# A change to a kernel

A Trainium2 kernel in raw Bass. Each change is traced through the code before it is run; then its result is given, and at the end why.

## The inputs

From the reference program:

~~~python
D_MODEL = 1024
BATCH = 1
SEQ = 128
DEPTH = 2
DEC_BATCH = 1
DEC_SEQ = 512
PAST_LEN = 128
GRID_W = 64
ROPE_THETA = 10000.0
Q_BLOCK = 128
EPS = 1e-6
HEAD_DIM = 64
CHUNK = 128
A_GROUPS = 8
A_GROUP_DIM = 64
A_WIDTH = A_GROUPS * A_GROUP_DIM
B_HEADS = 8
B_KV_HEADS = 2
B_GROUP = B_HEADS // B_KV_HEADS
B_WIDTH = B_HEADS * HEAD_DIM
EV_IN = 2 * A_WIDTH + B_WIDTH + 2 * B_KV_HEADS * HEAD_DIM
EV_SPLITS = (A_WIDTH, 2 * A_WIDTH, 2 * A_WIDTH + B_WIDTH, 2 * A_WIDTH + B_WIDTH + B_KV_HEADS * HEAD_DIM)
EV_OUT = A_WIDTH + B_WIDTH
C_HEADS = 8
C_NOPE = 64
C_ROPE = 32
C_V = 64
C_Q_LORA = 256
C_KV_LORA = 128
C_WIDTH = C_HEADS * C_V
D_WIDTH = 512
D_CONV = 3
OD_IN = C_Q_LORA + C_KV_LORA + C_ROPE + 3 * D_WIDTH
OD_SPLITS = (C_Q_LORA, C_Q_LORA + C_KV_LORA, C_Q_LORA + C_KV_LORA + C_ROPE,
             C_Q_LORA + C_KV_LORA + C_ROPE + D_WIDTH, C_Q_LORA + C_KV_LORA + C_ROPE + 2 * D_WIDTH)
OD_OUT = C_WIDTH + D_WIDTH
N_EXPERTS = 16
EXPERT_FF = 512
~~~

## The kernel

This version passes the check below. Parts that the changes do not touch are left out, as marked.

~~~python
from contextlib import ExitStack
import numpy as np
import concourse.bass as bass
from concourse import mybir
F32 = mybir.dt.float32
F32R = mybir.dt.float32r
U32 = mybir.dt.uint32
ALU = mybir.AluOpType
ACT = mybir.ActivationFunctionType
AX = mybir.AxisListType
P = 128
D = 1024
KD = D // P
NL, NC = 512, 128
T = NL + NC
HT = T // 2
NT = T // P
LAYERS = 2
# ... lines 19 to 21 left out
EPS = 1e-6
# ... lines 23 to 25 left out
KEYS = P + T
E = 16
CAP_L, CAP_C = 2 * NL // E, 2 * NC // E
CAP = CAP_L + CAP_C
FF = 512
CTX_ROW, RANKED = 32, 32 + E
NH = NL // 2
TILE_AT = (0, 2, 1, 3, 4)
# ... lines 34 to 36 left out
LAT, CTX = slice(0, NL), slice(NL, T)
GROUPS = (LAT, CTX)
# ... lines 39 to 48 left out
LKEYS = P + NL
PAIRS = HEADS // 2
# ... lines 51 to 65 left out
MOD_AT = {"start": [2, 3, 0, 1], "qk": [4, 5], "first scores": [6, 7], (0, "out"): [8, 9, 10], (0, "rank"): [11, 12],
# ... lines 67 to 77 left out
class PsumPlan:
# ... lines 79 to 82 left out
    def add(self, name, banks, reader, in_order=True):
        assert name not in self.full, name
        self.order.append(name)
        self.full[name] = len(self.order)
        self.reader[name], self.banks[name] = reader, banks
        if in_order:
            self.frees(name)
    def frees(self, name):
        self.count[self.reader[name]] += 1
        self.freed[name] = self.count[self.reader[name]]
# ... lines 93 to 98 left out
    def before(self, name):
        at, found = self.full[name] - 1, []
# ... lines 101 to 107 left out
def plan_psum():
# ... lines 109 to 122 left out
    scale, shift = MOD_AT["start"][:2], MOD_AT["start"][2:]
# ... lines 124 to 128 left out
    for L in range(LAYERS):
# ... lines 130 to 186 left out
        for n in range(len(STEPS) + LAG[L] + 1):
            if n < len(STEPS):
                p.add((L, "S", n), [0, 1, 2, 3], "act")
            if L == 0 and 1 <= n <= len(MOD_AT["first scores"]):
                p.add(("mod turned", MOD_AT["first scores"][n - 1]), [2 * n + 3], "dve")
            if L == 0 and n < len(MOD_AT["first scores"]):
                p.add(("mod rows", MOD_AT["first scores"][n]), [2 * n + 4], "act")
# ... lines 194 to 200 left out
        for m in range(KD):
            p.add((L, "out", m), [2 * (m % 3), 2 * (m % 3) + 1], "dve")
            if m // 2 < len(under):
                p.add(("mod turned" if m % 2 else "mod rows", under[m // 2]), [6 + m % 2], "dve" if m % 2 else "act")
            if m == 0:
                p.add((L, "shift turned"), [7], "act")
            if m == 4:
# ... lines 208 to 220 stand in the diff
        p.add(("mod turned", ranked[0]), [4], "dve", in_order=False)
        p.add(("mod rows", ranked[1]), [7], "act")
        p.add(("mod turned", ranked[1]), [5], "dve", in_order=False)
        if L == LAYERS - 1:
            for t in range(NT):
                p.add(("x out", t), [(6, 0, 2)[t % 3], (7, 1, 3)[t % 3]], "act")
        p.add((L, "gates ctx"), [2], "act")
        p.add((L, "gates"), [1], "dve"), p.add((L, "mirrored"), [3], "dve")
        for c in ranked:
            p.frees(("mod turned", c))
# ... lines 231 to 236 left out
        for b in range(2):
            one((L, "moe", f"ctx{b}"), "dve")
# ... lines 239 to 246 left out
    def piece(key, src, split, used, place=None):
# ... lines 248 to 255 left out
    after = {"va": lambda m: ("va", m, 2), "kv": lambda m: "v", "ckv": lambda m: "kr", "cq": lambda m: ("cq", 1)}
    def chunk(c, places=(None, None)):
        Lc, j = divmod(c, MODS)
        for half in range(2):
# ... lines 260 to 266 left out
    for L in range(LAYERS):
# ... lines 268 to 272 left out
        for kind, at in IN[L]:
# ... lines 274 to 312 left out
def first(e):
    return e if isinstance(e, int) else e[1]
def piece_number(e, what, add=0):
# ... lines 316 to 320 left out
def trunk(nc, a, out):
    plan = plan_psum()
    stream, piece, split_piece = plan_weights(a)
    with ExitStack() as ctx:
        def sb(name, n, dt=F32, rows=P):
            return ctx.enter_context(nc.sbuf_tensor(name, [rows, n], dt))
        def sem(name):
            return ctx.enter_context(nc.semaphore(name))
        xT_ = sb("xT", KD * T)
        stage = sb("stage", SLOTS * PIECE)
# ... lines 331 to 337 stand in the diff
        bcol = sb("bcol", 96)
        sT_ = sb("sT", 2 * KD)
        sP_ = sb("sP", 32 * KD)
        mod_ = sb("mod", LAYERS * 48 * 2)
        amul_ = sb("amul", LAYERS * 2 * 2 * KD)
        mrow = sb("mrow", MODC)
        stat = sb("stat", 16)
        small = sb("small", 320)
        bs = small[0:8, P:2 * P]
        arena = sb("arena", 13568)
        psum = ctx.enter_context(nc.psum_tensor("psum", [P, 8, 512], F32))
# ... lines 349 to 356 left out
        ident, ones_d, blk64 = cst[:, C_ID:C_ID + P], cst[:, C_ONED:C_ONED + P], cst[:, C_BLK:C_BLK + P]
# ... lines 358 to 369 left out
        sq = [arena[:, T * s:T * s + T] for s in range(2)]
# ... lines 371 to 374 left out
        router = router_[:, :].rearrange("p (l k e) -> p l k e", l=LAYERS, k=KD)
        rstd = arena[:, 1280:1920]
        var = sq[1]
# ... lines 378 to 424 left out
        h_sum = [arena[:, at:at + T] for at in [9248 + T * k for k in range(6)] + [6144, 2048]]
        htok = [arena[:, at:at + D] for at in (0, 1024, 4096, 5120, 2688)]
        xs = [t[0:CAP, 1024 + D * s:1024 + D * s + D].bitcast(F32) for t in (h_hi_, h_lo_) for s in range(2)]
        ysb = [arena[0:CAP, 4096 + D * s:4096 + D * s + D] for s in range(2)]
        work, work_both, work_ctx = (arena[rows, 7584:7584 + NH] for rows in (slice(0, 2 * E), slice(0, RANKED), slice(CTX_ROW, RANKED)))
        mirror, lists = arena[0:CAP_L, 7872:7872 + CAP_L], arena[0:CAP_L, 7936:7936 + 4 * E]
        first_wins, index_step = arena[0:CAP_L, 8000:8000 + E], arena[0:CAP_L, 8016:8016 + E]
        sig, hid = arena[0:CAP, 8224:8224 + FF], arena[0:CAP, 8736:8736 + FF]
        aff, aff_e = v3(arena, 8224, NT, E), v3(arena, 8304, NT, E)
# ... lines 434 to 440 stand in the diff
        vals = arena[0:RANKED, 7168:7168 + CAP_L]
        idx = arena[0:RANKED, 7248:7248 + CAP_L].bitcast(U32)
        idxf = arena[0:RANKED, 7328:7328 + CAP_L]
        gates = arena[0:CAP, 7408:7408 + E]
        slots = arena[0:CAP, 7424:7424 + E].bitcast(U32)
        x_hi, x_lo = v3(h_hi_, 0, KD, CAP), v3(h_lo_, 0, KD, CAP)
# ... lines 447 to 455 left out
        xtok = v3(arena, 7552, NT, D)
# ... lines 457 to 462 left out
        gate_turned = small[0:2 * KD, 0:P]
        consts_in, rows_in, x_in, router_in, sel_in, zeroed, zero_out = (
            sem(n) for n in ("consts_in", "rows_in", "x_in", "router_in", "sel_in", "zeroed", "zero_out"))
        psum_full = sem("psum_full")
        freed = {"act": sem("freed_act"), "dve": sem("freed_dve")}
        stage_in = [sem(f"stage_in{s}") for s in range(PLACES)]
# ... lines 469 to 475 stand in the diff
        sq_ready, sq_used, sq_added, h_scaled, h_hi_ready, h_lo_ready = (
            sem(n) for n in ("sq_ready", "sq_used", "sq_added", "h_scaled", "h_hi_ready", "h_lo_ready"))
        proj_norm, head_root_ready = sem("proj_norm"), sem("head_root_ready")
        roped = sem("roped")
        k_swapped, perm_ready = sem("k_swapped"), sem("perm_ready")
        cat_hi, cat_lo = sem("cat_hi"), sem("cat_lo")
        o_hi = sem("o_hi")
        new_out = sem("new_out")
        s_max, s_norm = sem("s_max"), sem("s_norm")
        aff_exp, aff_done, topk_done = (sem(n) for n in ("aff_exp", "aff_done", "topk_done"))
        h_out = [sem(f"h_out{s}") for s in range(NT)]
        mirror_zeroed, mirror_ready = sem("mirror_zeroed"), sem("mirror_ready")
        ranked_ctx, modulated = sem("ranked_ctx"), sem("modulated")
        gate_turned_out, gate_rows_in, gain_rows_in, x_stored = (
            sem(n) for n in ("gate_turned_out", "gate_rows_in", "gain_rows_in", "x_stored"))
        acc_out_in = [sem(f"acc_out_in{t}") for t in range(NT)]
        x_added, x_squared, mean_ready, y_done, y_out = (sem(n) for n in ("x_added", "x_squared", "mean_ready", "y_done", "y_out"))
        gathered = [sem(f"gathered{s}") for s in range(AHEAD)]
        rows_full, rows_hi, rows_lo, silu_done, hid_ready, hidT_full, hidT_hi, hidT_lo, y_ready = (
            sem(n) for n in ("rows_full", "rows_hi", "rows_lo", "silu_done", "hid_ready", "hidT_full", "hidT_hi", "hidT_lo", "y_ready"))
        hid_step = sem("hid_step")
        scattered, acc_in = sem("scattered"), [sem(f"acc_in{b}") for b in range(2)]
        dve_step, squares_joined = sem("dve_step"), sem("squares_joined")
        token_numbers, one_hot_ready, last_added = (sem(n) for n in ("token_numbers", "one_hot_ready", "last_added"))
        def filled(eng, name):
            eng.wait_ge(psum_full, plan.full[name])
        def emptied(eng, name):
            eng.wait_ge(freed[plan.reader[name]], plan.freed[name])
        def bank(name, i=0):
            return psum[:, plan.banks[name][i], :]
        def pair(name, rows=P, n=T):
            b = plan.banks[name][0]
            return psum[0:rows, b:b + 2, :].rearrange("p b n -> p (b n)")[:, 0:n]
# ... lines 509 to 511 left out
        def halves(name, rows=P):
            b = plan.banks[name][0]
            return psum[0:rows, b:b + 2, 0:HT]
        def two(t):
            return t.rearrange("p (b n) -> p b n", b=2)
# ... lines 517 to 555 left out
        def _(sp):
# ... lines 557 to 569 left out
            for L in range(LAYERS):
# ... lines 571 to 582 left out
                def expert_piece(e, what):
                    m, half = piece_number(e, what), int(what[1])
# ... lines 585 to 589 left out
                    if m < SLOTS + len(lent_places):
# ... lines 591 to 594 left out
                        else:
                            filled(sp, (L, "h", NT - 1))
                            if n in OUT_PLACES and L == LAYERS - 1:
                                sp.wait_ge(x_stored, 16 * NT)
# ... lines 599 to 610 left out
                for t in range(NT):
                    sp.wait_ge(rows_shifted, NT * L + t + 1)
# ... lines 613 to 631 left out
            sp.wait_ge(y_out, 16 * NT)
        @block.gpsimd
        def _(pool):
            def add_squares(L, which):
                for k in range(1, KD - 1):
                    pool.wait_ge(sq_ready, SQUARES[L, which] + k + 1)
                    if k >= 2:
                        pool.wait_ge(sq_added, (KD - 2) * ADDED[L, which] + k - 1)
                    nc.gpsimd.tensor_tensor(rstd, rstd, sq[k % 2], ALU.add).then_inc(sq_added, 1)
# ... lines 641 to 647 left out
            pool.wait_ge(router_zeroed, 1)
# ... lines 649 to 657 left out
            def clear(L):
                pool.dma_start(acc_dram[L].rearrange("(p t) (b n) -> p (t b) n", p=P, b=2),
                               zeros.rearrange("p (o n) -> p o n", o=1).to_broadcast([P, 2 * NT, D // 2])).then_inc(zero_out, 16)
            for L in range(LAYERS):
# ... lines 662 to 719 left out
                def scatter(e):
                    pool.wait_ge(y_ready, E * L + e + 1)
                    if e == 0 and L == LAYERS - 1:
                        pool.wait_ge(x_stored, 16 * NT)
# ... lines 724 to 748 left out
        def _(pe):
            squared, added = [0], [0]
            def begin(name):
                for other in plan.before(name):
                    emptied(pe, other)
            def mm(o, w, x, first, last):
                return pe.matmul(o, w, x, start=first, stop=last, skip_group_check=True)
            def norm_sum(name, weights, k, tiles=KD, at=0):
                squared[0] += 1
                pe.wait_ge(sq_ready, squared[0])
                mm(bank(name, 0), weights, sq[(at + k) % 2][:, LAT], k == 0, k == tiles - 1)
                ins = mm(bank(name, 1)[:, 0:NC], weights, sq[(at + k) % 2][:, CTX], k == 0, k == tiles - 1)
                ins.then_inc(sq_used if k < tiles - 1 else psum_full, 1)
# ... lines 762 to 765 left out
            def norm_sum_of_two(name):
# ... lines 767 to 772 left out
                pe.wait_ge(sq_ready, squared[0])
                mm(bank(name, 0), ones_d, sq[(KD - 1) % 2][:, LAT], False, True)
                mm(bank(name, 1)[:, 0:NC], ones_d, sq[(KD - 1) % 2][:, CTX], False, True).then_inc(psum_full, 1)
            def head_sums(name):
                begin(name)
                for m in range(5):
                    squared[0] += 1
                    pe.wait_ge(sq_ready, squared[0])
# ... lines 781 to 804 left out
            def mod_rows(c):
                begin(("mod rows", c))
                for half in range(2):
# ... lines 808 to 812 left out
                    ins.then_inc(psum_full if half else mod_used, 1)
# ... lines 814 to 829 left out
            def weights(key):
# ... lines 831 to 835 left out
            def project(key, names, at=(0, P), h0=None, tiles=tuple(range(KD)), halfway=None):
                hi, lo = weights(key)
                for name, c in zip(names, at):
                    begin(name)
                    for k in tiles:
# ... lines 841 to 845 left out
                        for half in range(2):
                            tk = slice(HT * half, HT * half + HT)
                            ins = passes(bank(name, half)[:, 0:HT], w, (h_hi[:, k, tk], h_lo[:, k, tk]), k == tiles[0], k == tiles[-1])
                    ins.then_inc(psum_full, 1)
            def project_by_rows(key, names, h0):
# ... lines 851 to 853 left out
                for k in range(KD):
                    h_tile(h0 + k + 1)
                    for name, c in zip(names, (0, P)):
                        for half in range(2):
                            tk = slice(HT * half, HT * half + HT)
# ... lines 859 to 864 left out
            pe.transpose(bank("cols")[:, 0:R_END], small[0:R_END, 0:P], ident[0:R_END, 0:R_END]).then_inc(psum_full, 1)
            pe.transpose(bank("bias cols")[:, 0:96], small[0:96, P:2 * P], ident[0:96, 0:96]).then_inc(psum_full, 1)
# ... lines 867 to 869 left out
            scale, shift = MOD_AT["start"][:2], MOD_AT["start"][2:]
# ... lines 871 to 879 left out
            for L in range(LAYERS):
                if L > 0:
                    name = (L, "norm", 0)
                    begin(name)
                    for k in range(JOINED + 1):
                        if k < JOINED:
                            pe.wait_ge(sq_ready, squared[0] + k + 1)
# ... lines 887 to 896 left out
                if L == 0:
                    def project_va(j):
# ... lines 899 to 901 left out
                        for k in range(KD):
                            for b, tiles in enumerate(((0, 1), (2, 3), (4,))):
                                for n, t in enumerate(tiles):
                                    tk = slice(P * t, P * t + P)
# ... lines 906 to 931 left out
                    pe.transpose(bank("cache k")[:, 0:P], small[:, 0:P], ident).then_inc(psum_full, 1)
# ... lines 933 to 936 left out
                    for m in QK_ORDER:
# ... lines 938 to 940 left out
                        mm(bank(name, 1)[:, 0:NC], pick_rows[:, P * m:P * m + P], head_root[:, CTX], True, True).then_inc(psum_full, 1)
# ... lines 942 to 968 left out
                    pe.transpose(bank("new k")[:, 0:P], kT[:, P + NL:KEYS], ident).then_inc(psum_full, 1)
# ... lines 970 to 974 left out
                else:
# ... lines 976 to 980 left out
                    pe.transpose(bank("cache ckv")[:, 0:P], small[:, 0:KVL], ident).then_inc(psum_full, 1)
# ... lines 982 to 993 left out
                    mm(bank("kr rot"), perm_odd, kr[:, P:P + NL], True, True).then_inc(psum_full, 1)
# ... lines 995 to 1018 left out
                    for r in range(2):
                        emptied(pe, ("qr", r))
                        begin(("qr rot", r))
                        mm(bank(("qr rot", r)), perm_odd, qr[:, r, LAT], True, True).then_inc(psum_full, 1)
                    begin("new ckv")
                    pe.transpose(bank("new ckv")[:, 0:P], ckv[:, P + NL:KEYS], ident).then_inc(psum_full, 1)
                    begin("new kr")
                    pe.transpose(bank("new kr")[:, 0:ROPE], kr[0:ROPE, P + NL:KEYS], ident[0:ROPE, 0:ROPE]).then_inc(psum_full, 1)
# ... lines 1027 to 1035 left out
                def scores(i):
# ... lines 1037 to 1039 left out
                    if STEPS[i] is None:
                        parts = [(512 * (j % 2) + P * (j // 2), j, CTX, slice(LKEYS, KEYS)) for j in range(PAIRS)]
                    else:
                        j, t = STEPS[i]
                        tk = slice(P * t, P * t + P)
                        parts = [(0, j, tk, slice(0, 512)), (512, j, tk, slice(512, LKEYS))]
# ... lines 1046 to 1074 left out
                def values(i):
# ... lines 1076 to 1078 left out
                    for n, (half, _) in enumerate(source_of(i)):
                        if n % 4 == 0:
                            emptied(pe, (L, "T", i, n // 4))
                        moving = pT[L][i % 2][:, P * n:P * n + P]
# ... lines 1083 to 1112 left out
                for m in range(KD):
# ... lines 1114 to 1119 left out
                    if m == 0:
                        name = (L, "shift turned")
                        begin(name)
                        pe.transpose(bank(name)[0:2 * KD, 0:P], mod_blocks_of(L, 3), ident).then_inc(psum_full, 1)
                    if m == 4:
                        name = (L, "shift logits")
                        begin(name)
                        pe.wait_ge(router_in, 32)
                        for k in range(KD):
                            g = 32 * (k % 4)
                            ins = mm(bank(name)[g:g + 32, 0:2], router[:, L, k, :], mod[:, L, 3, k, :], k < 4, k >= 4)
                        ins.then_inc(psum_full, 1)
                    if m == 6:
                        name = (L, "shift spread")
                        emptied(pe, (L, "shift logits"))
                        begin(name)
                        pe.wait_ge(fold_ready, 1)
# ... lines 1137 to 1180 stand in the diff
                for n in range(2):
                    both_halves = aff[:, 2 * n:2 * n + 2, :].rearrange("p t e -> p (t e)")
                    ins = pe.transpose(bank((L, "aff"))[0:2 * E, P * n:P * n + P], both_halves, ident)
# ... lines 1184 to 1189 stand in the diff
                turn_mod(ranked[0])
                mod_rows(ranked[1])
                turn_mod(ranked[1])
                if L == LAYERS - 1:
                    for t in range(NT):
                        begin(("x out", t))
                        for k in range(KD):
                            ins = pe.transpose(pair(("x out", t), n=D)[:, P * k:P * k + P], xT[:, k, P * t:P * t + P], ident)
                        ins.then_inc(psum_full, 1)
                pe.wait_ge(ranked_ctx, L + 1)
                begin((L, "gates ctx"))
                both = ident[CTX_ROW:RANKED, CTX_ROW:RANKED]
                mm(bank((L, "gates ctx"))[CAP_L:CAP, 0:E], vals[CTX_ROW:RANKED, 0:CAP_C], both, True, True)
                mm(bank((L, "gates ctx"))[CAP_L:CAP, E:2 * E], idxf[CTX_ROW:RANKED, 0:CAP_C], both, True, True).then_inc(psum_full, 1)
                pe.wait_ge(topk_done, L + 1)
                begin((L, "gates"))
                pe.transpose(bank((L, "gates"))[0:CAP_L, 0:2 * E], vals[0:2 * E, :], ident[0:2 * E, 0:2 * E])
                pe.transpose(bank((L, "gates"))[0:CAP_L, 2 * E:4 * E], idxf[0:2 * E, :], ident[0:2 * E, 0:2 * E]).then_inc(psum_full, 1)
# ... lines 1208 to 1212 left out
                if L == LAYERS - 1:
                    pe.wait_ge(modulated, 1)
                    begin("gate rows")
                    pe.transpose(bank("gate rows")[0:2 * KD, 0:P], mod_blocks_of(L, 5), ident).then_inc(psum_full, 1)
# ... lines 1217 to 1230 left out
                def rows_times(e, what, b):
                    hi, lo = expert_weights(e, what)
                    half = int(what[1])
# ... lines 1234 to 1318 left out
        def _(act):
            squares_used, logs = [0], [0]
            def freeing(ins):
                ins.then_inc(freed["act"], 1)
            def evacuate(name, dst, src, **kw):
                filled(act, name)
                freeing(nc.scalar.activation(dst, src, ACT.Copy, **kw))
            def split(key):
                pc = piece[key]
                act.wait_ge(stage_in[pc["place"]], arrived(pc["p"]))
                if pc["q"] >= SPLITS:
                    used(act, split_piece[pc["q"] - SPLITS])
                if key == ("ckv", 0):
                    (hi, src), (hi4, src4) = spread_key(w_hi, pc)
                    nc.scalar.activation(hi, src, ACT.Copy)
                    nc.scalar.activation(hi4, src4, ACT.Copy).then_inc(hi_ready, 1)
                    return
                nc.scalar.activation(split_slot(w_hi, pc["q"], pc["n"]), slot(pc), ACT.Copy).then_inc(hi_ready, 1)
            def squares_for_pool(L, which, before):
                under = MOD_AT[(L, "out")] if which == 1 else ()
                for k in range(KD):
                    if k == 0 and before is not None:
                        filled(act, before)
                    if k >= 3:
                        act.wait_ge(sq_added, (KD - 2) * ADDED[L, which] + k - 2)
                    emptied(act, x_last(L, which, k))
                    nc.scalar.activation(rstd if k == 0 else sq[k % 2], xT[:, k, :], ACT.Square).then_inc(sq_ready, 1)
                    if (L, which) == (0, 0) and k in (4, 6):
# ... lines 1347 to 1352 stand in the diff
                                 bank(name)[0:2 * KD, 0:P].rearrange("r (a b) -> r b a", b=8))
                        emptied(act, name)
                        for g in range(2):
                            act.dma_start(shift_dram[L, g].rearrange("(b k a) -> k b a", b=8, k=KD),
                                          shift_turned[g:2 * KD:2, :].rearrange("k (b a) -> k b a", b=8)).then_inc(shift_out, 16)
# ... lines 1358 to 1370 stand in the diff
                    for g, grp in enumerate(GROUPS):
                        ins = nc.scalar.activation(h_hi[:, k, grp], hf[k % 2][:, grp], ACT.Identity,
                                                   bias=mod[:, L, 0, k, g:g + 1])
                    ins.then_inc(h_hi_ready, 1)
                    if L == 0 and k == 1:
                        modulation("start", slice(3, None))
                    if L > 0 and k == 3:
                        modulation("next norm", slice(1, 2))
            def modulation(at, part=slice(None)):
                for c in MOD_AT[at][part]:
                    if mod_before(c) is not None:
                        filled(act, ("mod turned", mod_before(c)))
                    evacuate(("mod rows", c), mrow[:, :], bank(("mod rows", c)))
# ... lines 1384 to 1393 left out
            for r, n in ((R_EVQ, "ev_q_norm"), (R_EVK, "ev_k_norm")):
                for half in range(2):
                    act.dma_start(small[r:r + 1, HD * half:HD * half + HD], a[n]).then_inc(rows_in, 16)
            act.dma_start(small[0:96, P:2 * P], a["b_mod"].rearrange("l (k p) -> (l k) p", p=P)).then_inc(rows_in, 16)
            act.preload_act_table_set("natural_log_exp_and_others")
            evacuate("cols", cols[:, 0:R_END], bank("cols")[:, 0:R_END])
            evacuate("bias cols", bcol[:, :], bank("bias cols")[:, 0:96])
            emptied(act, "bias cols")
            for g, r in enumerate((R_C, R_CTX)):
# ... lines 1403 to 1414 stand in the diff
                        emptied(act, x_last(L, 0, k))
# ... lines 1416 to 1422 stand in the diff
                    split(key)
                if L == 0:
                    def evacuate_q(m):
                        evacuate(("q", m), two(qT[:, m, :]), halves(("q", m)))
                    def evacuate_va(j):
                        for b, (t0, n) in enumerate(((0, 2), (2, 2), (4, 1))):
                            evacuate(("va", j, b), va[:, t0:t0 + n, 256 * j:256 * j + 256],
# ... lines 1430 to 1432 left out
                    evacuate("wsT0", arena[:, 12672:12672 + 4 * P], bank("wsT0"))
                    filled(act, "wsT1")
                    nc.scalar.activation(arena[:, 12672 + 4 * P:12672 + 7 * P], bank("wsT1")[:, 0:3 * P], ACT.Copy)
                    freeing(nc.scalar.activation(wsT7, bank("wsT1")[:, 3 * P:4 * P], ACT.Copy))
                    evacuate("pick rows", pick_rows, pair("pick rows", 10, 5 * P), scale=float(HD))
# ... lines 1438 to 1441 left out
                    evacuate("k", two(kT[:, P:KEYS]), halves("k"))
                    evacuate("v", two(vT), halves("v"))
# ... lines 1444 to 1455 left out
                    nc.scalar.activation(head_root, head_var, ACT.Ln).then_inc(log_done, 1)
                    logs[0] += 1
                    act.wait_ge(log_done, logs[0])
                    nc.scalar.activation(head_root, head_root, ACT.Exp, scale=-0.5).then_inc(root_done, 1)
# ... lines 1460 to 1470 left out
                else:
# ... lines 1472 to 1477 left out
                    nc.scalar.activation(sq[0], cq[:, 0, :], ACT.Square).then_inc(sq_ready, 1)
                    nc.scalar.activation(sq[1], cq[:, 1, :], ACT.Square).then_inc(sq_ready, 1)
# ... lines 1480 to 1486 left out
                    nc.scalar.activation(sq[0], ckv[:, P:KEYS], ACT.Square).then_inc(sq_ready, 1)
                    squares_used[0] += 1
                    for name, squared, root in (("cq norm", sq[1], rstd), ("ckv norm", sq[0], rstd_kv)):
                        emptied(act, name)
                        nc.scalar.activation(root, squared, ACT.Ln).then_inc(log_done, 1)
                        logs[0] += 1
                    for n, root in enumerate((rstd, rstd_kv)):
                        act.wait_ge(log_done, logs[0] - 1 + n)
                        nc.scalar.activation(root, root, ACT.Exp, scale=-0.5).then_inc(root_done, 1)
# ... lines 1496 to 1540 left out
                def turned(i):
# ... lines 1542 to 1545 left out
                def head_out(i):
# ... lines 1547 to 1551 left out
                    if STEPS[i] is None:
                        dst, src = h_hi[:, kk:kk + PAIRS, CTX], bank(name).rearrange("p (j n) -> p j n", j=PAIRS)
                    else:
                        dst, src = h_hi[:, kk + STEPS[i][0], LAT], bank(name)
                    nc.scalar.activation(dst, src, ACT.Copy).then_inc(o_hi, 1)
                for n in range(len(STEPS) + LAG[L] + 2):
                    if n - LAG[L] - 2 >= 0:
                        head_out(n - LAG[L] - 2)
                    if n < len(STEPS):
                        exponent(n)
                    if L == 0 and n < len(MOD_AT["first scores"]):
                        modulation("first scores", slice(n, n + 1))
                    if 0 <= n - LAG[L] < len(STEPS):
# ... lines 1565 to 1574 stand in the diff
                def rows_scaled(t):
                    at = TILE_AT[t]
                    evacuate((L, "h", t), htok[t].rearrange("t (k q) -> t k q", k=KD),
                             pair((L, "h", t), n=D).rearrange("t (q k) -> t k q", k=KD), scale=token_root[:, at:at + 1])
                rows_scaled(0)
                evacuate((L, "aff"), work, bank((L, "aff"))[0:2 * E, 0:NH])
                evacuate((L, "aff ctx"), work_ctx[:, 0:NC], bank((L, "aff ctx"))[CTX_ROW:RANKED, 0:NC])
# ... lines 1582 to 1584 left out
                modulation((L, "rank"), slice(0, 1))
                rows_scaled(4)
                modulation((L, "rank"), slice(1, 2))
                if L == LAYERS - 1:
                    for t in range(NT):
                        evacuate(("x out", t), x_out[t], pair(("x out", t), n=D))
# ... lines 1591 to 1594 left out
                filled(act, (L, "gates ctx"))
# ... lines 1596 to 1620 left out
                def gate_silu(e):
                    act.wait_ge(moe_used, piece_number(e, "u1", 6 * n0 + 1))
                    nc.scalar.activation(sig, psum[0:CAP, 4 + first(e) % 2, :], ACT.Silu).then_inc(silu_done, 1)
# ... lines 1624 to 1667 left out
            def root_out_of(n):
                t = TAIL_ORDER[n]
                act.wait_ge(mean_ready, n + 1)
                nc.scalar.activation(root_out[:, t:t + 1], squares_out[:, t:t + 1], ACT.Ln).then_inc(log_done, 1)
                logs[0] += 1
                act.wait_ge(log_done, logs[0])
                nc.scalar.activation(root_out[:, t:t + 1], root_out[:, t:t + 1], ACT.Exp, scale=-0.5).then_inc(root_done, 1)
# ... lines 1675 to 1686 left out
        def _(dve):
            step_count, roots = [0], [0]
            def then(ins):
                step_count[0] += 1
                ins.then_inc(dve_step, 1)
                dve.wait_ge(dve_step, step_count[0])
            def freeing(ins):
                ins.then_inc(freed["dve"], 1)
            def rest(dst, src, hi):
                return nc.vector.tensor_tensor(dst, src, hi.bitcast(F32), ALU.subtract)
            def split(key):
                pc = piece[key]
                dve.wait_ge(hi_ready, pc["q"] + 1)
                if key == ("ckv", 0):
                    for (hi, src), (lo, _) in zip(spread_key(w_hi, pc), spread_key(w_lo, pc)):
                        ins = rest(lo, src, hi)
                    ins.then_inc(lo_ready, 1)
                    return
                rest(split_slot(w_lo, pc["q"], pc["n"]), slot(pc), split_slot(w_hi, pc["q"], pc["n"])).then_inc(lo_ready, 1)
# ... lines 1706 to 1709 left out
            def root_of(name, width=D):
                filled(dve, name)
                freeing(nc.vector.tensor_scalar(var, pair(name), D / width, EPS, ALU.mult, ALU.add))
                split(in_keys(name[0])[0])
                roots[0] += 1
                dve.wait_ge(root_done, roots[0])
                newton(var, rstd)
            def norm(L):
# ... lines 1718 to 1752 left out
            def turned_mod(c):
# ... lines 1754 to 1767 left out
                if j in (3, 9):
                    which, r = (0, R_N1) if j == 3 else (1, R_N2)
# ... lines 1770 to 1772 left out
                    then(ins)
            def modulation(at, part=slice(None)):
                for c in MOD_AT[at][part]:
                    turned_mod(c)
            then(nc.vector.memset(sP_[:, :], 0.0))
            nc.vector.memset(router_[:, :], 0.0).then_inc(router_zeroed, 1)
            dve.wait_ge(consts_in, 16)
            then(nc.vector.memset(pick_, 0.0))
# ... lines 1781 to 1784 left out
            then(nc.vector.tensor_scalar(sT_[:, :], sT_[:, :], 1.0, None, ALU.add))
            then(nc.vector.reciprocal(sT_[:, :], sT_[:, :]))
            for g, r in enumerate((R_C, R_CTX)):
                ins = nc.vector.tensor_tensor(sP[:, :, g], sT[:, :, g], cols[:, r:r + KD], ALU.mult)
            ins.then_inc(silu_ready, 1)
            for b in range(2):
                filled(dve, ("x", f"ctx{b}"))
                freeing(nc.vector.tensor_copy(xT[:, 4 * b:4 * b + 4, CTX], bank(("x", f"ctx{b}")).rearrange("p (k n) -> p k n", k=4)))
# ... lines 1793 to 1798 stand in the diff
                if g < 3:
                    then(ins)
            ins.then_inc(fold_ready, 1)
            modulation("start", slice(0, 2))
            root_of((0, "norm", 0))
            modulation("start", slice(2, 3))
            for L in range(LAYERS):
                keys = in_keys(L)
                norm(L)
                split(keys[1])
                if L > 0:
                    modulation("next norm")
                split(keys[2])
                if L == 0:
                    for key in keys[3:6]:
                        split(key)
                    filled(dve, "qk norm")
                    freeing(nc.vector.tensor_scalar(head_var, pair("qk norm", 10), EPS, None, ALU.add))
                    roots[0] += 1
                    dve.wait_ge(root_done, roots[0])
# ... lines 1819 to 1859 left out
                else:
# ... lines 1861 to 1870 left out
                    dve.wait_ge(root_done, roots[0])
# ... lines 1872 to 1877 left out
                    dve.wait_ge(root_done, roots[0])
# ... lines 1879 to 1985 left out
                for m in range(KD):
                    name = (L, "out", m)
                    filled(dve, name)
                    for src, tk, g in group_halves(name):
                        ins = nc.vector.scalar_tensor_tensor(xT[:, m, tk], src, mod[:, L, 2, m, g:g + 1], xT[:, m, tk], ALU.mult, ALU.add)
                    freeing(ins)
                    if m == 1:
                        split((L, "out", 3))
                    if m % 2 and m // 2 < len(MOD_AT[(L, "out")]):
                        modulation((L, "out"), slice(m // 2, m // 2 + 1))
                    if m == 6:
                        name = (L, "shift spread")
# ... lines 1998 to 2000 left out
                        freeing(nc.vector.tensor_copy(shift_part[:, 4:5, :], both[:, 1]))
                    if L == 0 and m == 5:
                        dve.wait_ge(zero_out, 16)
                    if m >= 3:
                        emptied(dve, (L, "out", m))
                    for k in (range(4) if m == 3 else (m,) if m > 3 else ()):
                        for g, grp in enumerate(GROUPS):
# ... lines 2008 to 2028 stand in the diff
                dve.wait_ge(aff_exp, L + 1)
                then(nc.vector.tensor_reduce(rowsum, aff_e[:, :, :], AX.X, ALU.add))
                then(nc.vector.reciprocal(rowsum, rowsum))
                nc.vector.tensor_tensor(aff[:, :, :], aff_e[:, :, :], rowsum.rearrange("p (t o) -> p t o", o=1).to_broadcast([P, NT, E]), ALU.mult)\
                    .then_inc(aff_done, 1)
                emptied(dve, (L, "aff ctx"))
                for r in range(CAP_L // 8):
                    rows, from_ = (slice(0, RANKED), work_both) if r < CAP_C // 8 else (slice(0, 2 * E), work)
                    c8 = slice(8 * r, 8 * r + 8)
                    then(nc.vector.max(vals[rows, c8], from_))
                    then(nc.vector.max_index(idx[rows, c8], vals[rows, c8], from_))
# ... lines 2040 to 2049 stand in the diff
                high, high_idx, low, low_idx = lists[:, 0:E], lists[:, 2 * E:3 * E], mirrored[:, E:2 * E], mirrored[:, 3 * E:4 * E]
                filled(dve, (L, "mirrored"))
                if L == 0:
                    dve.wait_ge(new_out, 32)
                nc.vector.tensor_tensor(first_wins, high, low, ALU.is_ge)
                then(nc.vector.scalar_tensor_tensor(index_step, high_idx, -float(NH), low_idx, ALU.add, ALU.subtract))
                then(nc.vector.tensor_tensor(index_step, index_step, first_wins, ALU.mult))
                nc.vector.tensor_tensor(gates[0:CAP_L, :], high, low, ALU.max)
                freeing(nc.vector.scalar_tensor_tensor(slots[0:CAP_L, :], index_step, float(NH), low_idx, ALU.add, ALU.add))
# ... lines 2059 to 2138 left out
            def mean_of(n):
                t = TAIL_ORDER[n]
                mean = squares_out[:, t:t + 1]
                dve.wait_ge(x_squared, n + 1)
                nc.vector.tensor_scalar(mean, mean, 1.0 / D, EPS, ALU.mult, ALU.add).then_inc(mean_ready, 1)
            def scale_rows(n):
                t = TAIL_ORDER[n]
                mean, root = squares_out[:, t:t + 1], root_out[:, t:t + 1]
                roots[0] += 1
                dve.wait_ge(root_done, roots[0])
# ... lines 2149 to 2153 left out
                nc.vector.scalar_tensor_tensor(dst, summed_rows(t), root, gain, ALU.mult, ALU.mult).then_inc(y_done, 1)
# ... lines 2155 to 2207 left out
~~~

## The check

Each version is built for the chip and then run in the instruction-level simulator with its race detector on. The run must end, and the outputs must be finite and agree with the reference within bounds. A version can fail by a data race, a semaphore race, a deadlock, NaN or inf, wrong values, a read of memory that it has not written, or a refusal by the build. The simulator fills memory that was never written with NaN and refuses most reads of bytes that still belong to an earlier tile.

## Change 1, to the kernel above

~~~diff
--- before.py
+++ after.py
@@ -208,13 +208,13 @@
                 p.add((L, "shift logits"), [7], "act")
             if m == 6:
                 p.add((L, "shift spread"), [6], "dve")
-        p.add((L, "logits"), [4, 5], "act")
-        p.add((L, "norm", 1), [6], "dve")
-        p.add((L, "logits turned"), [7], "dve")
-        for t in range(3):
+        p.add((L, "logits"), [4], "act"), p.add((L, "logits ctx"), [5], "dve")
+        p.add((L, "logits turned"), [6, 7], "dve")
+        for t in range(2):
             p.add((L, "h", t), [2 * t, 2 * t + 1], "act", in_order=False)
         p.add((L, "aff"), [6], "act", in_order=False), p.add((L, "aff ctx"), [7], "act", in_order=False)
-        p.frees((L, "h", 0)), p.frees((L, "aff")), p.frees((L, "aff ctx")), p.frees((L, "h", 1)), p.frees((L, "h", 2))
+        p.frees((L, "h", 0)), p.frees((L, "aff")), p.frees((L, "aff ctx")), p.frees((L, "h", 1))
+        p.add((L, "h", 2), [4, 5], "act")
         p.add((L, "h", 3), [0, 1], "act")
         p.add(("mod rows", ranked[0]), [6], "act")
         p.add((L, "h", 4), [2, 3], "act")
@@ -331,7 +331,7 @@
         w_hi, w_lo = sb("w_hi", SPLITS * PIECE, F32R), sb("w_lo", SPLITS * PIECE, F32R)
         h_hi_, h_lo_ = sb("h_hi", KD * T, F32R), sb("h_lo", KD * T, F32R)
         router_ = sb("router", LAYERS * KD * 32)
-        fold = sb("fold", E)
+        fold, mean_ = sb("fold", E), sb("mean", 32)
         cst = sb("cst", C_USED)
         cs = sb("cs", 2 * NL)
         cols = sb("cols", R_END + 1)
@@ -434,7 +434,8 @@
         lgT = arena[:, 8384:8384 + T]
         shift_logits = v3(arena, 8384, 2, P)
         shift_part = v3(arena, 13344, NT, E)
-        token_var, token_root = stat[:, 0:NT], stat[:, 8:8 + NT]
+        token_sums = arena[:, 9040:9040 + NT * (E + 1)].rearrange("p (t r) -> p t r", t=NT)
+        token_root = stat[:, 8:8 + NT]
         shift_turned = small[0:2 * KD, 0:P]
         shift_rows = [h_hi_[:, 3072 + D * g:3072 + D * g + D].bitcast(F32) for g in range(2)]
         rowmax, rowsum = arena[:, 9024:9029], arena[:, 9029:9034]
@@ -469,7 +470,7 @@
         hi_ready, lo_ready, mod_used, moe_used = (sem(n) for n in ("hi_ready", "lo_ready", "mod_used", "moe_used"))
         silu_ready, silu_exp = sem("silu_ready"), sem("silu_exp")
         pick_ready, cs_in, attn_w_in, cache_v_in, ukv_in = (sem(n) for n in ("pick_ready", "cs_in", "attn_w_in", "cache_v_in", "ukv_in"))
-        router_zeroed, fold_ready = sem("router_zeroed"), sem("fold_ready")
+        router_zeroed, fold_ready, mean_ones = sem("router_zeroed"), sem("fold_ready"), sem("mean_ones")
         shift_out, shift_in, token_root_ready, logits_ready, x_scaled, rows_shifted = (
             sem(n) for n in ("shift_out", "shift_in", "token_root_ready", "logits_ready", "x_scaled", "rows_shifted"))
         log_done, root_done = sem("log_done"), sem("root_done")
@@ -1137,44 +1138,40 @@
                         for g in range(2):
                             ins = mm(bank(name)[:, E * g:E * g + E], shift_logits[:, g, :], fold[:, :], g == 0, g == 1)
                         ins.then_inc(psum_full, 1)
-                name = (L, "logits")
-                begin(name)
-                def logits(tiles):
+                begin((L, "logits"))
+                begin((L, "logits ctx"))
+                def column_group(g, weights, moving, tk, first, last):
+                    o = bank((L, "logits")) if tk is LAT else bank((L, "logits ctx"))[:, 0:NC]
+                    return mm(o[32 * g:32 * g + 32, :], weights, moving[:, tk], first, last)
+                for tiles in ((0, 1, 2, 3), (4, 5, 6)):
                     pe.wait_ge(x_scaled, KD * L + tiles[-1] + 1)
-                    for half in range(2):
-                        tk = slice(HT * half, HT * half + HT)
+                    for tk in GROUPS:
                         for k in tiles:
-                            g = 32 * (k % 4)
-                            ins = mm(bank((L, "logits"), half)[g:g + 32, 0:HT], router[:, L, k, :], h_sum[k][:, tk], k < 4, k >= 4)
-                    return ins
-                def token_sums(squares, first):
-                    for t in range(NT):
-                        at = TILE_AT[t]
-                        ins = mm(bank((L, "norm", 1))[:, at:at + 1], squares[:, P * t:P * t + P], ones_d[:, 0:1], first and t == 0, not first)
-                    return ins
-                logits((0, 1, 2, 3))
-                logits((4, 5, 6))
-                begin((L, "norm", 1))
+                            column_group(k % 4, router[:, L, k, :], h_sum[k], tk, k < 4, k >= 4)
                 added[0] += KD - 2
+                squared[0] += KD
+                pe.wait_ge(mean_ones, 1)
                 pe.wait_ge(sq_added, added[0])
-                token_sums(rstd, True)
-                logits((7,)).then_inc(psum_full, 1)
-                squared[0] += KD
+                pe.wait_ge(x_scaled, KD * (L + 1))
                 pe.wait_ge(sq_ready, squared[0])
-                token_sums(sq[(KD - 1) % 2], False).then_inc(psum_full, 1)
-                emptied(pe, name)
+                for tk in GROUPS:
+                    column_group(3, router[:, L, KD - 1, :], h_sum[KD - 1], tk, False, True)
+                    column_group(0, mean_[:, :], rstd, tk, False, True)
+                    column_group(1, mean_[:, :], sq[(KD - 1) % 2], tk, False, True).then_inc(psum_full, 1)
                 name = (L, "logits turned")
+                emptied(pe, (L, "logits ctx"))
+                emptied(pe, (L, "logits"))
                 begin(name)
                 for t in range(NT):
-                    at = E * TILE_AT[t]
-                    ins = mm(bank(name)[:, at:at + E], lgT[:, P * t:P * t + P], fold[:, :], t == 0, t == NT - 1)
+                    at = P * TILE_AT[t]
+                    ins = pe.transpose(pair(name)[:, at:at + P], lgT[:, P * t:P * t + P], ident)
                 ins.then_inc(psum_full, 1)
                 def turn_tile(t):
                     begin((L, "h", t))
                     for k in range(KD):
                         ins = pe.transpose(pair((L, "h", t), n=D)[:, P * k:P * k + P], h_sum[k][:, P * t:P * t + P], ident)
                     ins.then_inc(psum_full, 1)
-                for t in range(3):
+                for t in range(2):
                     turn_tile(t)
                 pe.wait_ge(aff_done, L + 1)
                 begin((L, "aff"))
@@ -1184,6 +1181,7 @@
                 ins.then_inc(psum_full, 1)
                 begin((L, "aff ctx"))
                 mm(bank((L, "aff ctx"))[CTX_ROW:RANKED, 0:P], aff[:, 4, :], ident, True, True).then_inc(psum_full, 1)
+                turn_tile(2)
                 turn_tile(3)
                 mod_rows(ranked[0])
                 turn_tile(4)
@@ -1347,6 +1345,8 @@
                         modulation("start", slice(k // 2 - 2, k // 2 - 1))
                     if k % 2 == 0 and k // 2 < len(under):
                         modulation((L, "out"), slice(k // 2, k // 2 + 1))
+                    if which == 1 and k == 1:
+                        split((L, "out", 3))
                     if which == 1 and k == 0:
                         name = (L, "shift turned")
                         evacuate(name, shift_turned.rearrange("r (b a) -> r b a", b=8),
@@ -1358,13 +1358,12 @@
                     if which == 1 and k == 4:
                         evacuate((L, "shift logits"), shift_logits,
                                  bank((L, "shift logits"))[:, 0:2].rearrange("p (g o) -> p g o", o=1).to_broadcast([P, 2, P]))
-            def root_of(L, which):
-                emptied(act, (L, "norm", which))
-                squared, root = (var, rstd) if which == 0 else (token_var, token_root)
-                nc.scalar.activation(root, squared, ACT.Ln).then_inc(log_done, 1)
+            def root_of(L):
+                emptied(act, (L, "norm", 0))
+                nc.scalar.activation(rstd, var, ACT.Ln).then_inc(log_done, 1)
                 logs[0] += 1
                 act.wait_ge(log_done, logs[0])
-                nc.scalar.activation(root, root, ACT.Exp, scale=-0.5).then_inc(root_done, 1)
+                nc.scalar.activation(rstd, rstd, ACT.Exp, scale=-0.5).then_inc(root_done, 1)
             def shifted(L):
                 for k in range(KD):
                     act.wait_ge(h_scaled, KD * L + k + 1)
@@ -1403,12 +1402,12 @@
                 nc.scalar.activation(sT[:, :, g], cols[:, r:r + KD], ACT.Exp, scale=-1.0).then_inc(silu_exp, 1)
             squares_for_pool(0, 0, None)
             split(in_keys(0)[0])
-            root_of(0, 0)
+            root_of(0)
             modulation("start", slice(2, 3))
             for L in range(LAYERS):
                 keys = in_keys(L)
                 if L > 0:
-                    filled(act, (L - 1, "norm", 1))
+                    filled(act, (L - 1, "logits ctx"))
                     for k in range(KD):
                         if k >= 6:
                             act.wait_ge(sq_used, squares_used[0] + k - 5)
@@ -1416,7 +1415,7 @@
                         nc.scalar.activation(sq_between[k % 6], xT[:, k, :], ACT.Square).then_inc(sq_ready, 1)
                     squares_used[0] += JOINED
                     split(keys[0])
-                    root_of(L, 0)
+                    root_of(L)
                     modulation("next norm", slice(0, 1))
                 shifted(L)
                 for key in keys[1:3]:
@@ -1565,10 +1564,8 @@
                         turned(n - LAG[L])
                     if n == (7, 4)[L]:
                         split((L, "out", 2))
-                split((L, "out", 3))
                 squares_for_pool(L, 1, (L, "T", len(STEPS) - 1, 2))
-                evacuate((L, "logits"), two(lgT), halves((L, "logits")))
-                root_of(L, 1)
+                evacuate((L, "logits"), lgT[:, LAT], bank((L, "logits")))
                 act.wait_ge(logits_ready, L + 1)
                 nc.scalar.activation(aff_e[:, :, :].rearrange("p t e -> p (t e)"), aff[:, :, :].rearrange("p t e -> p (t e)"),
                                      ACT.Exp).then_inc(aff_exp, 1)
@@ -1793,6 +1790,8 @@
             for k in range(KD):
                 filled(dve, ("x", k))
                 freeing(nc.vector.tensor_copy(xT[:, k, LAT], bank(("x", k))))
+            then(nc.vector.memset(mean_[:, :], 0.0))
+            nc.vector.tensor_copy(mean_[:, E:E + 1], ones_d[:, 0:1]).then_inc(mean_ones, 1)
             for g in range(1, 4):
                 src = fold[:, :] if g > 1 else ident[:, 0:E]
                 ins = nc.vector.tensor_tensor(fold[:, :], src, ident[:, 32 * g:32 * g + E], ALU.add)
@@ -2008,21 +2007,20 @@
                             ins = nc.vector.tensor_scalar(h_sum[k][:, grp], xT[:, k, grp], amul[:, L, 1, k, g:g + 1], None, ALU.mult)
                         ins.then_inc(x_scaled, 1)
                 then(nc.vector.memset(work_ctx[:, NC:NH], -1.0))
-                filled(dve, (L, "norm", 1))
-                freeing(nc.vector.tensor_scalar(token_var, bank((L, "norm", 1))[:, 0:NT], 1.0, EPS, ALU.mult, ALU.add))
-                roots[0] += 1
-                dve.wait_ge(root_done, roots[0])
-                then(nc.vector.tensor_tensor(token_var, token_var, token_root, ALU.mult))
-                then(nc.vector.scalar_tensor_tensor(token_var, token_var, -0.5, token_root, ALU.mult, ALU.mult))
-                nc.vector.scalar_tensor_tensor(token_root, token_var, 1.5, token_root, ALU.add, ALU.mult).then_inc(token_root_ready, 1)
+                filled(dve, (L, "logits ctx"))
+                freeing(nc.vector.tensor_copy(lgT[:, CTX], bank((L, "logits ctx"))[:, 0:NC]))
                 name = (L, "logits turned")
                 filled(dve, name)
+                parts = pair(name).rearrange("p (t g r) -> p t r g", t=NT, g=4)[:, :, 0:E + 1, :]
+                freeing(nc.vector.tensor_reduce(token_sums, parts, AX.X, ALU.add))
+                emptied(dve, name)
+                root = token_root.rearrange("p (t o) -> p t o", o=1)
+                nc.vector.tensor_scalar(root, token_sums[:, :, E:E + 1], EPS, -0.5, ALU.add, ALU.mult).then_inc(token_root_ready, 1)
                 dve.wait_ge(token_root_ready, L + 1)
-                lg = bank(name)[:, 0:NT * E].rearrange("p (t e) -> p t e", t=NT)
+                lg = token_sums[:, :, 0:E]
                 def spread(x):
                     return x.rearrange("p (t o) -> p t o", o=1).to_broadcast([P, NT, E])
-                freeing(nc.vector.tensor_tensor(aff[:, :, :], lg, spread(token_root), ALU.mult))
-                emptied(dve, name)
+                then(nc.vector.tensor_tensor(aff[:, :, :], lg, spread(token_root), ALU.mult))
                 then(nc.vector.tensor_tensor(aff[:, :, :], aff[:, :, :], shift_part, ALU.add))
                 then(nc.vector.tensor_reduce(rowmax, aff[:, :, :], AX.X, ALU.max))
                 nc.vector.tensor_tensor(aff[:, :, :], aff[:, :, :], spread(rowmax), ALU.subtract).then_inc(logits_ready, 1)
@@ -2040,10 +2038,10 @@
                     if r < CAP_L // 8 - 1:
                         then(nc.vector.match_replace(from_, vals[rows, c8], from_, -1.0))
                     if r == CAP_C // 8 - 1:
-                        ctx_idx = idxf[CTX_ROW:RANKED, 0:CAP_C]
-                        then(nc.vector.tensor_copy(ctx_idx, idx[CTX_ROW:RANKED, 0:CAP_C]))
-                        nc.vector.tensor_scalar(ctx_idx, ctx_idx, float(NL), None, ALU.add).then_inc(ranked_ctx, 1)
-                nc.vector.tensor_copy(idxf[0:2 * E, :], idx[0:2 * E, :]).then_inc(topk_done, 1)
+                        found = idx[CTX_ROW:RANKED, 0:CAP_C]
+                        nc.vector.scalar_tensor_tensor(idxf[CTX_ROW:RANKED, 0:CAP_C], found, float(NL), found, ALU.add, ALU.max).then_inc(ranked_ctx, 1)
+                found = idx[0:2 * E, :]
+                nc.vector.scalar_tensor_tensor(idxf[0:2 * E, :], found, 0.0, found, ALU.add, ALU.max).then_inc(topk_done, 1)
                 filled(dve, (L, "gates"))
                 freeing(nc.vector.tensor_copy(lists, bank((L, "gates"))[0:CAP_L, 0:4 * E]))
                 mirrored = bank((L, "mirrored"))[0:CAP_L, :]
~~~

### Trace

1. Hunks, in order.
- Plan: "logits" becomes bank 4 (act), with new "logits ctx" in bank 5 (dve). "norm 1" goes. "logits turned" takes banks 6 and 7. "h 2" moves after "aff ctx" into banks 4 and 5.
- SBUF: `mean_` [128, 32] is added. `token_sums` lies at arena 9040 to 9125. `token_var` goes.
- Semaphore `mean_ones` is added.
- PE: logits by `column_group`, with mean columns folded in. Five transposes replace the fold matmuls. `turn_tile(2)` follows "aff ctx".
- ACT: `split((L, "out", 3))` moves into the squares loop. `root_of` loses `which`, and the second root call goes. Only the LAT half of `lgT` is evacuated.
- DVE: `mean_` is built. The CTX half is copied, a reduce makes `token_sums`, and a new `tensor_scalar` makes `token_root`. The index conversions become `scalar_tensor_tensor`.

2. Does the PSUM fill order match the plan? The plan numbers logits, logits ctx, logits turned, h0, h1, aff, aff ctx, h2, h3. PE's final loop increments `psum_full` for LAT first (logits) and CTX second (logits ctx). Turned, `turn_tile` 0 and 1, aff, aff ctx, `turn_tile(2)` and `turn_tile(3)` follow. The orders agree. On the act side the frees run h0, aff, aff ctx, h1, h2, h3. ACT prints `rows_scaled(0)`, aff, aff ctx; lines 1582 to 1584, which should hold tiles 1 to 3, are left out. "h 2" in banks 4 and 5 begins after the readers of logits and logits ctx, which PE has already waited for with `emptied`.

3. Do the accumulation flags hold? Tile k goes to partitions 32*(k%4). k = 0..3 start, each in its own quadrant of bank 4 (LAT) or bank 5 (CTX). k = 4, 5, 6 add to quadrants 0, 1, 2, and k = 7 adds to quadrant 3 with start False. The mean matmuls add to quadrants 0 and 1, also with start False. The Trainium skill's PSUM page puts the clear at bank times quadrant, so no start wipes another group. All 32 columns of each group are written, so the transposes read no unwritten row.

4. Where does the mean land? `mean_` is zero except column 16, copied from `ones_d[:, 0:1]`. Group 0 row 16 receives the `rstd` sums and group 1 row 48 the last square. Router columns 16 to 31 were cleared by `memset(router_[:, :], 0.0)`; the router load is left out, but the old fold also used only 16 columns per group. After the transpose, `(t g r)` with t = 5, g = 4 gives r = 32; reducing over g for r = 0..16 yields sixteen logits and the mean square at E. This sum was formerly scaled by 1.0 in the removed `tensor_scalar`, so the scale of `ones_d` is the same mean.

5. Are `mean_` writes ordered before PE reads? The memset goes through `then`, the copy increments `mean_ones`, and PE has `pe.wait_ge(mean_ones, 1)`. `ones_d` is part of `cst`, and `dve.wait_ge(consts_in, 16)` stands earlier. Closed.

6. Do squares and scaled tiles arrive first? `squared[0] += KD` now precedes the waits, and PE still waits `sq_added`, `x_scaled >= KD * (L + 1)` and `sq_ready`. sq[1] and `rstd` are both complete by those counts. In layer 1, ACT's `filled(act, (L - 1, "logits ctx"))` is the last fill of that group, after every read of the squares.

7. Is `lgT` safe? ACT writes 8384 to 8896 and DVE writes 8896 to 9024, which are disjoint. `shift_logits` overlaps the former, but PE reads it in "shift spread" before the logits fill, and matmuls complete in program order. PE waits for both frees before the transposes. `token_sums` starts at 9040, beyond `rowsum`'s end at 9034, and ends at 9125, below `h_sum` at 9248.

8. Can the moved split deadlock? DVE at m = 1 frees "out 1" and then waits for `hi_ready` in `split((L, "out", 3))`. ACT at k = 1 waits through `x_last(L, 1, 1)`, whose body is left out; taken as "out 1", its free precedes DVE's wait. The modulation and "shift turned" at k = 0 need PE work of m = 0 only, and DVE already showed that piece 3 is not needed for m = 0 and 1. No cycle appears.

9. Do the root counts still pair? ACT's removed `root_of(L, 1)` gave one `root_done`; DVE's removed block held the matching `roots[0] += 1` and wait. `logs[0]` is incremented where `log_done` is. Balanced.

10. What does `token_root` hold now? Before, ACT computed Ln and then Exp with scale -0.5, giving (mean + EPS)^(-1/2), and DVE refined it with one Newton step. Now:
`nc.vector.tensor_scalar(root, token_sums[:, :, E:E + 1], EPS, -0.5, ALU.add, ALU.mult)`.
The first operation adds EPS, and the second multiplies by -0.5. The result is -0.5 * (mean + EPS). For a mean square of 1 it is about -0.5 where 1.0 is due; for 4 it is -2 where 0.5 is due. Is there a later correction? The next line waits for `token_root_ready`, then `spread(token_root)` multiplies the logits directly. No Ln, Exp or power follows, because `root_of` now works on `rstd` only.

11. How far does this go? `aff` becomes the router logits times a negative number plus `shift_part`, so expert order is largely reversed before the softmax, and the ranked tokens change. `rows_scaled` also uses `scale=token_root[:, at:at + 1]`, so every row given to the experts has the wrong sign and size. It happens for every token in both layers. The numbers stay finite: the row maximum is subtracted before Exp, and nothing divides by zero.

12. Order around that write: the reduce frees its name, `emptied(dve, name)` orders the `tensor_scalar` after it, and the wait on `token_root_ready` orders the multiply. No race arises there.

13. The index conversions: (idx + 512) max idx gives idx + 512, and (idx + 0) max idx gives idx, exact in fp32. Both inputs start on the same partition, 32 or 0. `then` on `max_index` precedes them, with r = 1 for the context. Closed.

14. Weighing: plan, semaphores, banks and bytes close on the printed lines; the missing inverse square root is certain on every schedule and raises no error by itself. The forecast is a finished run with finite outputs that disagree with the reference.

Verdict before the run: it gives wrong values (chance of passing: 4 in 100).

### Result

The version produced NaN or inf.

~~~text
NonfiniteError: psum has 772 nonfinite elements, 1.884765625%
~~~

## Trying a fix

Step 10 found it: `token_root` lacks its inverse square root. The message's 772 elements at 1.884765625% imply 40960, matching 80 by 512, the operand read by `gate_silu`. Wrongly scaled expert rows likely grew there until fp32 overflowed. The repair must supply exponent -0.5 in `tensor_scalar` itself.

~~~diff
--- before.py
+++ after.py
@@ -2016,5 +2016,5 @@
                 emptied(dve, name)
                 root = token_root.rearrange("p (t o) -> p t o", o=1)
-                nc.vector.tensor_scalar(root, token_sums[:, :, E:E + 1], EPS, -0.5, ALU.add, ALU.mult).then_inc(token_root_ready, 1)
+                nc.vector.tensor_scalar(root, token_sums[:, :, E:E + 1], EPS, -0.5, ALU.add, ALU.pow).then_inc(token_root_ready, 1)
                 dve.wait_ge(token_root_ready, L + 1)
                 lg = token_sums[:, :, 0:E]
~~~

The second operation now raises mean plus EPS to -0.5, so both the logits and `rows_scaled` get the normalising factor, and expert inputs return to ordinary size. No semaphore, bank or byte changes. The risks are that `ALU.pow` is absent from the printed kernel, that its accuracy disturbs a close ranking, or that the nonfinite values hid a second fault. The sound ordering in steps 2, 5 and 12 outweighs these. Chance of passing: 90 in 100.

The patched version was refused by the build.

~~~text
DOES NOT COMPILE: (TensorScalarPtr: I-11066)Source Kernel "kernel:"File "kernel.py",line 2018 [INTERNAL_ERROR] [NCC_IXCG864] ISA check failed
 6# 0x00005611943E159B in bin/walrus_driver
[cut]
~~~

### A second try, on top of the first

The run shows that the first patch fell short: its operation was refused before any simulation, so the missing root of step 10 is still open. The message is cut; it names TensorScalarPtr, kernel.py line 2018 and NCC_IXCG864. Counted from the header `+2007,20`, line 2018 is the `tensor_scalar` that adds EPS and then applied `ALU.pow`; the first version, with `ALU.mult` there, built. The power form is therefore refused. A repair can supply the inverse root from operations that the passing kernel uses: Ln, Exp with scale -0.5 and one Newton step. The column sums, transposes and reduce of the change can stay. DVE must publish mean plus EPS before ACT reads it; the free of "logits turned", moved to that write, does so without a new semaphore.

~~~diff
--- before.py
+++ after.py
@@ -436,5 +436,5 @@
         shift_part = v3(arena, 13344, NT, E)
         token_sums = arena[:, 9040:9040 + NT * (E + 1)].rearrange("p (t r) -> p t r", t=NT)
-        token_root = stat[:, 8:8 + NT]
+        token_var, token_root = stat[:, 0:NT], stat[:, 8:8 + NT]
         shift_turned = small[0:2 * KD, 0:P]
         shift_rows = [h_hi_[:, 3072 + D * g:3072 + D * g + D].bitcast(F32) for g in range(2)]
@@ -1567,4 +1567,9 @@
                 squares_for_pool(L, 1, (L, "T", len(STEPS) - 1, 2))
                 evacuate((L, "logits"), lgT[:, LAT], bank((L, "logits")))
+                emptied(act, (L, "logits turned"))
+                nc.scalar.activation(token_root, token_var, ACT.Ln).then_inc(log_done, 1)
+                logs[0] += 1
+                act.wait_ge(log_done, logs[0])
+                nc.scalar.activation(token_root, token_root, ACT.Exp, scale=-0.5).then_inc(root_done, 1)
                 act.wait_ge(logits_ready, L + 1)
                 nc.scalar.activation(aff_e[:, :, :].rearrange("p t e -> p (t e)"), aff[:, :, :].rearrange("p t e -> p (t e)"),
@@ -2013,8 +2018,12 @@
                 filled(dve, name)
                 parts = pair(name).rearrange("p (t g r) -> p t r g", t=NT, g=4)[:, :, 0:E + 1, :]
-                freeing(nc.vector.tensor_reduce(token_sums, parts, AX.X, ALU.add))
+                then(nc.vector.tensor_reduce(token_sums, parts, AX.X, ALU.add))
+                freeing(nc.vector.tensor_scalar(token_var.rearrange("p (t o) -> p t o", o=1), token_sums[:, :, E:E + 1], EPS, None, ALU.add))
                 emptied(dve, name)
-                root = token_root.rearrange("p (t o) -> p t o", o=1)
-                nc.vector.tensor_scalar(root, token_sums[:, :, E:E + 1], EPS, -0.5, ALU.add, ALU.pow).then_inc(token_root_ready, 1)
+                roots[0] += 1
+                dve.wait_ge(root_done, roots[0])
+                then(nc.vector.tensor_tensor(token_var, token_var, token_root, ALU.mult))
+                then(nc.vector.scalar_tensor_tensor(token_var, token_var, -0.5, token_root, ALU.mult, ALU.mult))
+                nc.vector.scalar_tensor_tensor(token_root, token_var, 1.5, token_root, ALU.add, ALU.mult).then_inc(token_root_ready, 1)
                 dve.wait_ge(token_root_ready, L + 1)
                 lg = token_sums[:, :, 0:E]
~~~

ACT frees "logits" before it waits for "logits turned", so PE can transpose and DVE can reduce: no cycle. Each layer adds one `root_done` and one matching wait, and the free count is unchanged. `token_var` returns to the columns it had in the passing kernel. The remaining risk is a second fault behind the nonfinite values, or a left-out use of those columns; the reused arithmetic is otherwise proven. Chance of passing: 84 in 100.

The patched version passed the check.

The pass confirms that the missing inverse root caused the failure, and the check finds no second fault behind it; the patched version was not run on a chip. The first try's sentence that the repair "must supply exponent -0.5 in `tensor_scalar` itself" was false: `ACT.Ln`, `ACT.Exp` and a Newton step outside that instruction supply it. Overflow is not confirmed, nor that the message means "the operand read by `gate_silu`": 128 by 320 also gives 40960. The patch cures the fault. It gives up the root without ACT, and banks 6 and 7 are freed one DVE instruction later. No other printed place needs mending.

## Why change 1 failed

The deciding rule comes from the code: an RMS scale must shrink as its row grows. Before the change, `ACT.Ln`, `ACT.Exp` with `scale=-0.5` and the Newton step ensured that.

The changed scale grows: a row of size s becomes about 0.5 * s^3, and a gate-times-up product goes as s^6, over two layers toward s^36. Overflow is likely, but input sizes and the lines that multiply and add back are not printed. A chip would compute the same wrong scale.

The trace in hindsight. Step 10 found the cause, and the patched version removes exactly that. Step 11 then failed: "The numbers stay finite: the row maximum is subtracted before Exp, and nothing divides by zero." It bounded only the softmax and assumed the expert path was bounded too. Step 14 built "finite outputs" on that; its statement that the missing root "raises no error by itself" and the verdict of wrong values fell with it.

Step 11 quoted `scale=token_root[:, at:at + 1]` without following its size. Printed code pointed to the growth: `rows_scaled` multiplies a row by a factor quadratic in that row, `gate_silu` applies `ACT.Silu` to the gate, and `range(LAYERS)` runs the expert path twice. The product with up and the return to the residual are in lines left out, and the input magnitudes are not printed, so certainty was not available, but a claim of finiteness was not supported either.

To carry over. When a change replaces a normalising scale, work out how the scaled rows grow through every product and layer before calling the error finite; bounding the softmax alone does not bound the expert path.
